# Current activation row moved from SBUF to two PSUM banks, with the PEER query, score and table banks reassigned

A Trainium2 kernel in raw Bass, reviewed for correctness before it was run.

## The reference

~~~python
import jax, jax.numpy as jnp
from jax import lax
import numpy as np
D_MODEL = 1024
BATCH = 1
SEQ = 512
DEPTH = 1
GRID_W = 64
CTX_LEN = 256
D_CONV = 512
CONV_W = 3
D_RWKV = 512
HEAD_SIZE = 64
N_RWKV_HEADS = D_RWKV // HEAD_SIZE
D_MIX = D_CONV + D_RWKV
D_DECAY_LORA = 64
D_AAA_LORA = 64
D_GATE_LORA = 128
COL_SIZES = (D_CONV, D_CONV, D_CONV, D_RWKV, D_RWKV, D_RWKV, D_GATE_LORA, D_DECAY_LORA, D_DECAY_LORA, D_AAA_LORA, D_AAA_LORA)
COL_SPLITS = (512, 1024, 1536, 2048, 2560, 3072, 3200, 3264, 3328, 3392)
D_IN_PROJ = 3 * D_CONV + 3 * D_RWKV + D_GATE_LORA + 2 * D_DECAY_LORA + 2 * D_AAA_LORA
N_KEYS = 128
N_EXPERTS = N_KEYS * N_KEYS
PEER_HEADS = 8
PEER_TOPK = 16
D_QUERY = 256
D_HALF = D_QUERY // 2
PEER_CHUNK = 128
NORM_EPS = 1e-6
LNX_EPS = 64e-5
kernel_name = 'hybrid_conv_rwkv7_peer_dit_layer'
def _rmsnorm(x, g):
    xf = x.astype(jnp.float32)
    xf = xf * lax.rsqrt(jnp.mean(xf * xf, axis=-1, keepdims=True) + NORM_EPS)
    return xf.astype(x.dtype) * g
def _modulate(h, shift, scale):
    return h * (1 + scale) + shift
def _neighbours(z):
    pad = [(0, 0)] * (z.ndim - 2) + [(1, 1), (0, 0)]
    zp = jnp.pad(z, pad)
    return zp[..., :-2, :], zp[..., 2:, :]
def _conv3(z, w):
    prev, nxt = _neighbours(z)
    return w[0] * prev + w[1] * z + w[2] * nxt
def _token_shift(z, mu_prev, mu_next):
    prev, nxt = _neighbours(z)
    return z + mu_prev * (prev - z) + mu_next * (nxt - z)
def _wkv_scan(s0, r, w, k, v, kk, a, reverse):
    xs = tuple(jnp.moveaxis(z, 1, 0) for z in (r, w, k, v, kk, a))
    def step(s, inp):
        r_t, w_t, k_t, v_t, kk_t, a_t = inp
        sa = jnp.einsum('bhvk,bhk->bhv', s, kk_t)
        s = (s * w_t[:, :, None, :]
             - sa[..., :, None] * (kk_t * a_t)[:, :, None, :]
             + v_t[..., :, None] * k_t[:, :, None, :])
        return s, jnp.einsum('bhvk,bhk->bhv', s, r_t)
    s_fin, ys = lax.scan(step, s0, xs, reverse=reverse)
    return s_fin, jnp.moveaxis(ys, 0, 1)
def _token_mixer(h, s0_fwd, s0_bwd, on_grid, with_output, w_in, w_out, conv_w, tshift_mu,
                 decay_w0, decay_w2, iclr_a0, iclr_a2, gate_w2, k_k, k_a, r_k, lnx_g, lnx_b):
    bsz, length, _ = h.shape
    (xb, xc_gate, xc, r, k, v, g_lo, wf_lo, wb_lo, af_lo, ab_lo) = jnp.split(h @ w_in, COL_SPLITS, axis=-1)
    def heads(z):
        return z.astype(jnp.float32).reshape(bsz, length, N_RWKV_HEADS, HEAD_SIZE)
    r = _token_shift(r, tshift_mu[0, 0], tshift_mu[1, 0])
    k = _token_shift(k, tshift_mu[0, 1], tshift_mu[1, 1])
    v = _token_shift(v, tshift_mu[0, 2], tshift_mu[1, 2])
    r_h, k_h, v_h = heads(r), heads(k), heads(v)
    kk = k_h * k_k.astype(jnp.float32).reshape(N_RWKV_HEADS, HEAD_SIZE)
    kk = kk * lax.rsqrt(jnp.sum(kk * kk, axis=-1, keepdims=True) + 1e-12)
    k_a_h = k_a.astype(jnp.float32).reshape(N_RWKV_HEADS, HEAD_SIZE)
    finals, outs = [], []
    for d, (lo_w, lo_a, s0) in enumerate(((wf_lo, af_lo, s0_fwd), (wb_lo, ab_lo, s0_bwd))):
        logw = -jax.nn.softplus(-(decay_w0[d] + jnp.tanh(lo_w) @ decay_w2[d]).astype(jnp.float32)) - 0.5
        decay = heads(jnp.exp(-jnp.exp(logw)))
        a = heads(jax.nn.sigmoid(iclr_a0[d] + lo_a @ iclr_a2[d]))
        k_d = k_h * (1 + (a - 1) * k_a_h)
        s_fin, y_d = _wkv_scan(s0, r_h, decay, k_d, v_h, kk, a, reverse=(d == 1))
        finals.append(s_fin)
        outs.append(y_d)
    if not with_output:
        return None, finals[0], finals[1]
    y = outs[0] + outs[1]
    mu = jnp.mean(y, axis=-1, keepdims=True)
    var = jnp.mean(jnp.square(y - mu), axis=-1, keepdims=True)
    y = ((y - mu) * lax.rsqrt(var + LNX_EPS)).reshape(bsz, length, D_RWKV) * lnx_g + lnx_b
    bonus = jnp.sum(r_h * k_h * r_k.astype(jnp.float32), axis=-1, keepdims=True) * v_h
    y = (y + bonus.reshape(bsz, length, D_RWKV)).astype(h.dtype)
    y_rwkv = y * (jax.nn.sigmoid(g_lo) @ gate_w2)
    z = xc_gate * xc
    if on_grid:
        rows = length // GRID_W
        z = _conv3(z.reshape(bsz, rows, GRID_W, D_CONV), conv_w).reshape(bsz, length, D_CONV)
    else:
        z = _conv3(z, conv_w)
    y_conv = xb * z
    out = jnp.concatenate([y_conv, y_rwkv], axis=-1) @ w_out
    return out, finals[0], finals[1]
def _peer(h, wq, subkeys, u, v):
    bsz, length, dim = h.shape
    chunks = h.reshape(-1, PEER_CHUNK, dim)
    def chunk_fn(hc):
        q = (hc @ wq).reshape(PEER_CHUNK, PEER_HEADS, 2, D_HALF)
        s = jnp.einsum('chsd,hskd->chsk', q, subkeys)
        vals, idx = lax.top_k(s, PEER_TOPK)
        cand = vals[:, :, 0, :, None] + vals[:, :, 1, None, :]
        cand_idx = idx[:, :, 0, :, None] * N_KEYS + idx[:, :, 1, None, :]
        sc, pos = lax.top_k(cand.reshape(PEER_CHUNK, PEER_HEADS, PEER_TOPK * PEER_TOPK), PEER_TOPK)
        ex = jnp.take_along_axis(cand_idx.reshape(PEER_CHUNK, PEER_HEADS, PEER_TOPK * PEER_TOPK), pos, axis=-1)
        g = jax.nn.softmax(sc.astype(jnp.float32), axis=-1).astype(hc.dtype)
        act = jax.nn.gelu(jnp.einsum('chkd,cd->chk', u[ex], hc), approximate=False)
        return jnp.einsum('chk,chkd->cd', g * act, v[ex])
    return lax.map(chunk_fn, chunks).reshape(bsz, length, dim)
def setup_inputs(seed: int = 0) -> dict:
    key = jax.random.key(seed)
    ks = jax.random.split(key, 25)
    L, D = DEPTH, D_MODEL
    def nrm(k, shape, s):
        return jax.random.normal(k, shape, jnp.float32) * s
    return {
        'x': nrm(ks[0], (BATCH, SEQ, D), 1.0),
        'c': nrm(ks[1], (BATCH, D), 1.0),
        'ctx': nrm(ks[2], (BATCH, CTX_LEN, D), 1.0),
        'c_ctx': nrm(ks[3], (D,), 1.0),
        'w_mod': nrm(ks[4], (L, D, 6 * D), 0.5 * D ** -0.5),
        'b_mod': nrm(ks[5], (L, 6 * D), 0.01),
        'norm_gains': 1.0 + nrm(ks[6], (L, 4, D), 0.05),
        'w_in': nrm(ks[7], (L, D, D_IN_PROJ), D ** -0.5),
        'w_out': nrm(ks[8], (L, D_MIX, D), D_MIX ** -0.5),
        'conv_w': nrm(ks[9], (L, CONV_W, D_CONV), CONV_W ** -0.5),
        'tshift_mu': jax.random.uniform(ks[10], (L, 2, 3, D_RWKV), jnp.float32, 0.0, 0.5),
        'decay_w0': jax.random.uniform(ks[11], (L, 2, D_RWKV), jnp.float32, -6.0, 0.0),
        'decay_w2': nrm(ks[12], (L, 2, D_DECAY_LORA, D_RWKV), 0.5 * D_DECAY_LORA ** -0.5),
        'iclr_a0': nrm(ks[13], (L, 2, D_RWKV), 0.5),
        'iclr_a2': nrm(ks[14], (L, 2, D_AAA_LORA, D_RWKV), 0.5 * D_AAA_LORA ** -0.5),
        'gate_w2': nrm(ks[15], (L, D_GATE_LORA, D_RWKV), D_GATE_LORA ** -0.5),
        'k_k': 0.85 + nrm(ks[16], (L, D_RWKV), 0.05),
        'k_a': 1.0 + nrm(ks[17], (L, D_RWKV), 0.05),
        'r_k': nrm(ks[18], (L, N_RWKV_HEADS, HEAD_SIZE), 0.1),
        'lnx_g': 1.0 + nrm(ks[19], (L, D_RWKV), 0.05),
        'lnx_b': nrm(ks[20], (L, D_RWKV), 0.01),
        'peer_wq': nrm(ks[21], (L, D, PEER_HEADS * D_QUERY), D ** -0.5),
        'peer_subkeys': nrm(ks[22], (L, PEER_HEADS, 2, N_KEYS, D_HALF), D_HALF ** -0.5),
        'peer_u': nrm(ks[23], (L, N_EXPERTS, D), D ** -0.5),
        'peer_v': nrm(ks[24], (L, N_EXPERTS, D), D ** -0.5),
    }
def reference(x, c, ctx, c_ctx, w_mod, b_mod, norm_gains, w_in, w_out, conv_w, tshift_mu,
              decay_w0, decay_w2, iclr_a0, iclr_a2, gate_w2, k_k, k_a, r_k, lnx_g, lnx_b,
              peer_wq, peer_subkeys, peer_u, peer_v):
    bsz = x.shape[0]
    s_zero = jnp.zeros((bsz, N_RWKV_HEADS, HEAD_SIZE, HEAD_SIZE), jnp.float32)
    for l in range(DEPTH):
        last = l == DEPTH - 1
        mp = dict(w_in=w_in[l], w_out=w_out[l], conv_w=conv_w[l], tshift_mu=tshift_mu[l],
                  decay_w0=decay_w0[l], decay_w2=decay_w2[l], iclr_a0=iclr_a0[l], iclr_a2=iclr_a2[l],
                  gate_w2=gate_w2[l], k_k=k_k[l], k_a=k_a[l], r_k=r_k[l], lnx_g=lnx_g[l], lnx_b=lnx_b[l])
        ng = norm_gains[l]
        mod_lat = (jax.nn.silu(c) @ w_mod[l] + b_mod[l])[:, None, :]
        sh1, sc1, gt1, sh2, sc2, gt2 = jnp.split(mod_lat, 6, axis=-1)
        mod_ctx = jax.nn.silu(c_ctx) @ w_mod[l] + b_mod[l]
        csh1, csc1, cgt1, csh2, csc2, cgt2 = jnp.split(mod_ctx, 6, axis=-1)
        hc = _modulate(_rmsnorm(ctx, ng[0]), csh1, csc1)
        yc, st_fwd, st_bwd = _token_mixer(hc, s_zero, s_zero, False, not last, **mp)
        hx = _modulate(_rmsnorm(x, ng[0]), sh1, sc1)
        yx, _, _ = _token_mixer(hx, st_fwd, st_bwd, True, True, **mp)
        x = x + gt1 * _rmsnorm(yx, ng[1])
        if not last:
            ctx = ctx + cgt1 * _rmsnorm(yc, ng[1])
        hx = _modulate(_rmsnorm(x, ng[2]), sh2, sc2)
        x = x + gt2 * _rmsnorm(_peer(hx, peer_wq[l], peer_subkeys[l], peer_u[l], peer_v[l]), ng[3])
        if not last:
            hc = _modulate(_rmsnorm(ctx, ng[2]), csh2, csc2)
            ctx = ctx + cgt2 * _rmsnorm(_peer(hc, peer_wq[l], peer_subkeys[l], peer_u[l], peer_v[l]), ng[3])
    return x
_drawn_inputs = setup_inputs
def setup_inputs(seed=0):
    import zlib
    import numpy as np
    out = dict(_drawn_inputs(seed))
    spreads = {}
    factors = {'lnx_b': 5.396}
    for name, (base, spread) in spreads.items():
        noise = np.random.default_rng([zlib.crc32(name.encode()), seed]).standard_normal(out[name].shape)
        drawn = base * np.exp(spread * noise) if base else spread * noise
        out[name] = __import__('jax').numpy.asarray(drawn.astype(out[name].dtype))
    for name, factor in factors.items():
        out[name] = (out[name] * factor).astype(out[name].dtype)
    return out
~~~

## The kernel before

This version passed the check below.

Parts that the change does not touch are left out, as marked.

~~~python
import concourse.bass as bass
from concourse import mybir
from contextlib import ExitStack
F32 = mybir.dt.float32
U32 = mybir.dt.uint32
ALU = mybir.AluOpType
ACT = mybir.ActivationFunctionType
AX = mybir.AxisListType
P = 128
D = 1024
KT = D // P
T = 512
TC = 256
TT = T + TC
NT = T // P
NTC = TC // P
GRID = 64
DH = 64
PAIRS = 4
C = 64
NCH = TT // C
NXC = T // C
NB = 4
NORM_EPS = 1e-6
LNX_EPS = 64e-5
DECAY = 0.6065306597126334
HEADS = 8
KEYS = 128
TOPK = 16
ROWS = [(0, 1, 16), (1, 1, 8), (2, 1, 5), (3, 1, 4), (4, 1, 3), (5, 3, 2), (8, 8, 1)]
PAIR_STEPS = 40
NCAND = sum(m * w for _, m, w in ROWS)
(MP_R, MP_K, MP_V, MN_R, MN_K, MN_V, W0_F, W0_B, A0_F, A0_B, K_K, K_A, R_K, LNX_G, LNX_B,
 CV0, CV1, CV2) = range(18)
NPAR = 18
(C0_R, C0_K, C0_V, OMKA) = range(18, 22)
NPP = 22
LINKS = 14
SUB = 16
TRI = DH // SUB * (SUB * DH + SUB)
RING = 8
def layer(nc, x, c, ctx_in, c_ctx, w_mod, b_mod, norm_gains, w_in, w_out, conv_w, tshift_mu,
          decay_w0, decay_w2, iclr_a0, iclr_a2, gate_w2, k_k, k_a, r_k, lnx_g, lnx_b,
          peer_wq, peer_subkeys, peer_u, peer_v, out):
    with ExitStack() as stack:
        _layer(nc, stack, x, c, ctx_in, c_ctx, w_mod, b_mod, norm_gains, w_in, w_out, conv_w, tshift_mu,
               decay_w0, decay_w2, iclr_a0, iclr_a2, gate_w2, k_k, k_a, r_k, lnx_g, lnx_b,
               peer_wq, peer_subkeys, peer_u, peer_v, out)
def _layer(nc, stack, x, c, ctx_in, c_ctx, w_mod, b_mod, norm_gains, w_in, w_out, conv_w, tshift_mu,
           decay_w0, decay_w2, iclr_a0, iclr_a2, gate_w2, k_k, k_a, r_k, lnx_g, lnx_b,
           peer_wq, peer_subkeys, peer_u, peer_v, out):
    ARENA = 53120
    MOD = ARENA - 2048 - 7 * D
    arena = stack.enter_context(nc.sbuf_tensor("arena", [P, ARENA], F32))
    psum = [stack.enter_context(nc.psum_tensor(f"bank{i}", [P, 512], F32)) for i in range(8)]
    class Cut:
        def __init__(self, at, end=ARENA):
            self.at, self.end = at, end
        def __call__(self, *shape):
            n = 1
            for s in shape:
                n *= s
            a = arena[:, self.at:self.at + n]
            self.at += n
            assert self.at <= self.end, (self.at, self.end)
            if len(shape) == 2:
                a = a.rearrange("p (a b) -> p a b", b=shape[1])
            elif len(shape) == 3:
                a = a.rearrange("p (a b c) -> p a b c", b=shape[1], c=shape[2])
            elif len(shape) == 4:
                a = a.rearrange("p (a b c d) -> p a b c d", b=shape[1], c=shape[2], d=shape[3])
            return a
    def sem(name):
        return stack.enter_context(nc.semaphore(name))
# ... lines 75 to 82 left out
    eps = keep(4)
    silu_col = keep(KT, 2)
    yconv = keep(PAIRS, T)
    bonus = keep(PAIRS, T)
    gate = keep(PAIRS, T)
    pc_all = keep(2 * PAIRS, NCH)
    KEEP_END = keep.at
    cut = Cut(KEEP_END)
    hT = cut(KT, TT)
    wring = cut(3, KT, P)
    s3 = cut.at
    ctxn = cut(NTC, D)
    wm = cut(8, KT, 2 * P)
    prow = cut(P)
    prow2 = cut(P)
# ... lines 98 to 100 left out
    pcolA = cut(P)
    cc = cut(2, KT)
    ccs = cut(2, KT)
    ssq = cut(8)
    rstd = cut(8)
    tab = cut(KT, 2)
    assert cut.at <= ARENA - 2048
    cut = Cut(s3)
    lo_w = cut(TT)
# ... lines 110 to 135 left out
    CONV_BANKS = [(0, 2, 3), (5, 6, 7)]
# ... lines 137 to 139 left out
    CO, XO = 1, TC + 3
# ... lines 141 to 144 left out
    NBD = cut(2, NB, P)
    MBD0 = cut(2, NB, P)
    ZZ = cut(2, NB, P)
    XX = cut(2, NB, P)
    AA = cut(2, NB, P)
    ysum = cut(PAIRS, NXC, DH)
    BKTs, MBDs = [BKT0, cut(2, NB, P)], [MBD0, cut(2, NB, P)]
    LE = cut(3, 2, NB * P)
    LO = cut(3, 2, NB * P)
    QQ = cut(3, 2, NB * P)
    KVP = cut(3, 2, NB * P)
    SV = cut(3, 2, NB * P)
    RB = cut(2, P)
    TMPS = cut(2, P)
# ... lines 159 to 163 left out
    assert cut.at <= MOD
    cut = Cut(ARENA - 2048)
    msk_e = cut(2, P)
    msk_o = cut(2, P)
# ... lines 168 to 170 left out
    sub_ident = cut(SUB, SUB)
    cut = Cut(MOD, ARENA - 2048)
    wmr = cut(KT, 256)
    silb = cut(KT, P)
    rows = cut(4, D)
    g1row, sh2row, a2row, g2row = (rows[:, i, :] for i in range(4))
    cut = Cut(KEEP_END + 8192)
    H2N = cut(NT, D)
    SC = arena[:, KEEP_END:KEEP_END + (NT + 1) * 2048].rearrange("p (t h k) -> p t h k", h=2 * HEADS, k=KEYS)
    brow = arena[:, KEEP_END:KEEP_END + 7 * D]
    ysq = H2N.rearrange("p a b -> p (a b)")[:, 2048:4096].rearrange("p (a x v) -> p a x v", x=NXC, v=DH)
    assert cut.at == KEEP_END + 8192 + 4096
    h2T = cut(KT, T)
    YT = h2T.rearrange("p a b -> p (a b)").rearrange("p (i c) -> p i c", c=P)
    u_ring = cut(RING, D)
    v_ring = cut(RING, D)
    wo = u_ring
    wqA = v_ring.rearrange("p s (k n) -> p s k n", k=KT)
    square_dump5 = cut(D)
    stats5 = cut(96)
    yrw = arena[:, ARENA - 2048:].rearrange("p (a b) -> p a b", b=T)
    normed5 = arena[:, KEEP_END:KEEP_END + D]
    h2cur = arena[:, ARENA - 2048:ARENA - 1024]
    out_tile = arena[:, ARENA - 1024:]
    cut = Cut(cut.at, MOD + 6 * D)
    diag = cut(4, P)
    SCs = cut(2, 2, KEYS)
    scores_left = cut(2, KEYS)
    one_hot = cut(TOPK, NCAND)
    v16a = cut(TOPK)
    i16 = cut(2, TOPK)
    cand = cut(64)
    cand_left = cut(64)
    iot = cut(64)
    top = cut(TOPK)
    pos = cut(TOPK)
    idx = cut(4, TOPK)
    neg_largest = cut(2)
    prob = cut(TOPK)
    exp_sum = cut(2)
    softmax_w = cut(2, TOPK)
    acts = cut(2, TOPK)
    gelu_dot = cut(2, TOPK)
    expert_w = cut(2, TOPK)
    final_stats = cut(8)
    table_bank = psum[5]
    v16b = table_bank[:, 0:16]
    i16fb = table_bank[:, 16:32]
    posf = table_bank[:, 32:48]
    expert_f32 = table_bank[:, 48:64]
    cand_number = table_bank[:, 64:128]
    v16 = [v16a, v16b]
    square_dump = gate.rearrange("p a b -> p (a b)")[:, 0:512]
    wq2 = yconv.rearrange("p a b -> p (a b)").rearrange("p (s k n) -> p s k n", s=2, k=KT)
    skn = gate.rearrange("p a b -> p (a b)").rearrange("p (s n) -> p s n", n=P)
    skT = bonus.rearrange("p a b -> p (a b)").rearrange("p (s n) -> p s n", n=P)
    qT = arena[:, KEEP_END + 2048:KEEP_END + 3072].rearrange("p (s n) -> p s n", n=T)
    qB = gate.rearrange("p a b -> p (a b)")[:, 1024:1024 + 6 * P].rearrange("p (s n) -> p s n", n=3 * P)
    def v3(a):
        return a.rearrange("p (i c) -> p i c", c=P)
    bk_dram = nc.dram_tensor("bk_scratch", [2 * PAIRS, P, NCH * P], F32, kind="Internal").ap()
    kr_dram = nc.dram_tensor("kr_scratch", [2 * PAIRS, P, NCH * P], F32, kind="Internal").ap()
    vs_dram = nc.dram_tensor("vs_scratch", [PAIRS, P, NCH * P], F32, kind="Internal").ap()
    tri_dram = nc.dram_tensor("tri_scratch", [2 * 2 * NB * TRI], F32, kind="Internal").ap()
    inv_dram = nc.dram_tensor("inv_scratch", [2, 2 * NB * 8, SUB * SUB], F32, kind="Internal").ap()
# ... lines 236 to 319 left out
    subkeys_transposed = sem("subkeys_transposed")
    subkeys_moved = sem("subkeys_moved")
    queries_done = sem("queries")
    queries_moved = sem("queries_moved")
    scores_done = sem("scores")
    scores_moved = sem("scores_moved")
    late_queries = sem("late_queries")
    late_queries_moved = sem("late_queries_moved")
    late_scores_done = sem("late_scores")
    late_scores_moved = sem("late_scores_moved")
    iota_made = sem("iota_made")
    scores_staged = sem("scores_staged")
# ... lines 332 to 346 left out
    passed = sem("waits_passed")
    block = stack.enter_context(nc.Block())
    x_v = x[0].rearrange("(t p) d -> t p d", p=P)
    ctx_v = ctx_in[0].rearrange("(t p) d -> t p d", p=P)
    wmod_v = w_mod[0].rearrange("(p k) n -> p k n", k=KT)
    win_v = w_in[0].rearrange("(k p) n -> p k n", p=P)
    def credit(engine, semaphore, n):
# ... lines 354 to 358 left out
    ORDER = [[0, 1, 2], [0, 2, 1]]
    ITEMS = [[0, 1, 2, 3], [3, 2, 1, 0]]
    FP = {"bkT": 1, "vT": 2, "kv": 3, "ge": 4, "go": 5, "nT": 6}
    FS = {"bkT": 1, "vT": 2, "m": 3}
    FV = {"kv": 1, "ge": 2, "go": 3}
    BP = {"a0": 1, "z0": 2, "a1": 3, "t0": 4, "x1": 5, "q": 6}
    BS = {"x0": 1, "q": 2}
    BV = {"z": 1, "x": 2, "a0": 3, "z0": 4, "a1": 5, "x1": 6}
    NFP, NFS, NFV, NBP, NBS, NBV = (len(t) for t in (FP, FS, FV, BP, BS, BV))
    SUB_STEPS = 2 * (SUB - 2) + 2
    NBLK = 3 * PAIRS
# ... lines 370 to 372 left out
    MOD_BLOCKS = [[0], [1], [2, 3]]
    LOW, HIGH, ALL = slice(0, DH), slice(DH, P), slice(0, P)
# ... lines 375 to 503 left out
    def pool4(pool):
# ... lines 505 to 512 left out
        pool.wait_ge(n_zeroed, 6)
        nc.gpsimd.tensor_copy(silb, silu_col[:, :, 0:1].broadcast_to([P, KT, P])).then_inc(silu_spread, 1)
        S = slice(0, 8 * 2 * NB)
        inv, tri = sub_inv[S, 0], sub[S]
# ... lines 517 to 539 left out
    def scalar4(act):
# ... lines 541 to 563 left out
        def front_copies(p, b):
            n = 3 * p + b
            for d in range(2):
                act.wait_ge(front_products[d], NFP * n + FP["bkT"])
                if n >= 2:
                    act.wait_ge(back_products[d], NBP * (n - 2) + BP["q"])
                nc.scalar.activation(BKTs[n % 2][:, d], v3(W1[d][:, :]), ACT.Identity).then_inc(front_scalar[d], 1)
                act.wait_ge(front_products[d], NFP * n + FP["vT"])
                if p:
                    act.wait_ge(state_read[d], 12 * (p - 1) + 4 * b + 4)
                    act.wait_ge(state_written[d], 11 * (p - 1) + min(4 * b + 4, 11))
                nc.scalar.activation(v3(SV[:, b, d]), v3(W2[d][:, :]), ACT.Identity).then_inc(front_scalar[d], 1)
        def front_turned(p, b):
            n = 3 * p + b
            for d in range(1, -1, -1):
                act.wait_ge(front_products[d], NFP * n + FP["nT"])
                nc.scalar.activation(MBDs[n % 2][:, d], v3(W2[d][:, :]), ACT.Identity).then_inc(front_scalar[d], 1)
        def front(p, b):
            front_copies(p, b)
            front_turned(p, b)
        def do(p, b, nxt, chain):
# ... lines 585 to 597 left out
            for d in range(2):
                act.wait_ge(back_products[d], NBP * n + BP["t0"])
                nc.scalar.activation(XX[:, d], v3(W2[d][:, :]), ACT.Identity).then_inc(back_scalar[d], 1)
            if chain:
                chain_copies(chain, 2, 1)
# ... lines 603 to 606 left out
            for d in range(2):
                act.wait_ge(back_products[d], NBP * n + BP["q"])
                if p:
                    act.wait_ge(chunk_applied[d], 12 * (p - 1) + 4 * b + 4)
                nc.scalar.activation(v3(QQ[:, b, d]), v3(W2[d][:, :]), ACT.Identity).then_inc(back_scalar[d], 1)
            if chain:
                chain_copies(chain, 3, 1)
# ... lines 614 to 618 left out
    def vector4(dve):
        def split(cp, cb, i):
# ... lines 621 to 625 left out
            for d in range(2):
# ... lines 627 to 630 left out
                nc.vector.scalar_tensor_tensor(TMPS[:, d], v3(SV[:, cb, d])[:, ci], pc_all[:, 2 * cp + d, c:c + 1],
                                               v3(KVP[:, cb, d])[:, ci], ALU.mult, ALU.add).then_inc(state_decayed[d], 1)
        def advance(cp, cb, i):
            if (cb, i) == (2, 3):
# ... lines 635 to 654 left out
        def even_products(p, b):
            n = 3 * p + b
            BKT = BKTs[n % 2]
            for d in range(2):
# ... lines 659 to 667 left out
                nc.vector.tensor_tensor(BKT[LOW, d, :, DH:P], g[LOW, :, DH:P], bcast(msk_e[:, d], LOW, slice(DH, P)), ALU.mult)
                nc.vector.tensor_tensor(v3(LE[:, b, d])[HIGH], g[HIGH], bcast(msk_e[:, d], HIGH, ALL), ALU.mult).then_inc(front_vector[d], 1)
        def masked_odd(p, b):
            n = 3 * p + b
            BKT = BKTs[n % 2]
# ... lines 673 to 690 left out
        def do(p, b, nxt, chain):
# ... lines 692 to 708 left out
            for d in range(2):
                dve.wait_ge(back_products[d], NBP * n + BP["a0"])
                nc.vector.tensor_tensor(AA[:, d], v3(W1[d][:, :]), bcast(lvl[:, d, 0], ALL, ALL), ALU.mult).then_inc(back_vector[d], 1)
            if chain:
                advance(*chain, 1)
            for d in range(2):
                dve.wait_ge(back_products[d], NBP * n + BP["z0"])
                nc.vector.tensor_tensor(ZZ[:, d], v3(W2[d][:, :]), ZZ[:, d], ALU.add).then_inc(back_vector[d], 1)
            if chain:
                split(*chain, 2)
            for d in range(2):
                dve.wait_ge(back_products[d], NBP * n + BP["a1"])
                nc.vector.tensor_tensor(AA[:, d], v3(W1[d][:, :]), bcast(lvl[:, d, 1], ALL, ALL), ALU.mult).then_inc(back_vector[d], 1)
            if chain:
                advance(*chain, 2)
            for d in range(2):
                dve.wait_ge(back_products[d], NBP * n + BP["x1"])
                nc.vector.tensor_tensor(XX[:, d], v3(W1[d][:, :]), XX[:, d], ALU.add).then_inc(back_vector[d], 1)
            if chain:
                split(*chain, 3)
# ... lines 729 to 737 left out
    def tensor4(pe):
        def read_state(cp, cb, i):
            for d in range(2):
                ci = ITEMS[d][i]
                if i == 0:
                    pe.wait_ge(reads_loaded[d], 32 * (3 * cp + cb) + 32)
                if not (cb == 0 and i == 0):
                    pe.wait_ge(state_written[d], 11 * cp + 4 * cb + i)
                yc = 8 * cp + max(4 * (cb - 1) + i, 0)
                if yc:
                    pe.wait_ge(y_from_state[d], yc)
                if cp or cb or i:
                    pe.wait_ge(state_read_split[d], 12 * cp + 4 * cb + i)
                nc.tensor.matmul(C1[d][:, 0:DH], v3(LE[:, cb, d])[:, ci], v3(SV[:, cb, d])[:, ci, 0:DH], start=True, stop=True)
                nc.tensor.matmul(C1[d][:, DH:P], v3(LO[:, cb, d])[:, ci], v3(SV[:, cb, d])[:, ci, DH:P], start=True,
                                 stop=True).then_inc(state_read[d], 1)
        def apply_chunk(cp, cb, i):
            for d in range(2):
# ... lines 756 to 762 left out
                if cp or cb or i:
                    pe.wait_ge(state_written[d], 11 * cp + 4 * cb + i)
                nc.tensor.matmul(C2[d][:, 0:P], v3(QQ[:, cb, d])[:, ci], RB[:, d], start=True, stop=True).then_inc(chunk_applied[d], 1)
        def mod_row(p, j):
            if p == 0 and j == 0:
                pe.wait_ge(silu_spread, 1)
            if p or j >= 2:
# ... lines 770 to 777 left out
            pe.wait_ge(wmod_row_weights, 64 * p + 16 * j + 16)
            for k in range(KT):
                m = nc.tensor.matmul(C1[j % 2][:, P:P + 256], silb[:, k, :], wmr[:, k, :], start=k == 0, stop=k == KT - 1)
            m.then_inc(modulation_rows, 1)
        def four(f, s):
# ... lines 783 to 796 left out
        def key_values(p, b):
            n = 3 * p + b
            BKT = BKTs[n % 2]
            for d in range(2):
                pe.wait_ge(front_scalar[d], NFS * n + FS["vT"])
                four(lambda i: nc.tensor.matmul(W1[d][:, P * i:P * i + P], BKT[:, d, i], v3(SV[:, b, d])[:, i],
                                                start=True, stop=True), front_products[d])
                if n == 0 and d == 0:
                    pe.wait_ge(n_zeroed, 6)
                four(lambda i: nc.tensor.matmul(W2[d][:, P * i:P * i + P], BKs[:, d, i], KRx[:, d, i, 0],
# ... lines 807 to 823 left out
        def do(p, b, nxt, chain):
            n = 3 * p + b
            MBD, BKT = MBDs[n % 2], BKTs[n % 2]
# ... lines 827 to 878 left out
            for d in range(2):
                pe.wait_ge(back_vector[d], NBV * n + BV["x1"])
                four(lambda i: nc.tensor.matmul(W2[d][:, P * i:P * i + P], XX[:, d, i], BKT[:, d, i],
                                                start=True, stop=True), back_products[d])
            if chain:
                apply_chunk(*chain, 3)
        def tail():
            for i in range(NB):
                read_state(PAIRS - 1, 2, i)
                apply_chunk(PAIRS - 1, 2, i)
        steps4(front, do, tail)
    wout_v = w_out[0].rearrange("(k p) n -> p k n", p=P)
    wq_v = peer_wq[0].rearrange("(k p) n -> p k n", p=P)
    skey_v = peer_subkeys[0].rearrange("h s k d -> k (h s) d")
    HS = 2 * HEADS
    def sync5(sp):
        sp.wait_ge(y_summed, PAIRS)
        for i in range(2):
            sp.dma_start(wo[:, 4 * i:4 * i + 4], wout_v[:, 4 * i:4 * i + 4]).then_inc(wout_loaded[i], 16)
        sp.dma_start(brow[:, 0:4 * D], b_mod[0, 2 * D:6 * D].unsqueeze(0).broadcast_to([P, 4 * D])).then_inc(rows_loaded, 16)
        sp.dma_start(brow[:, 4 * D:7 * D], norm_gains[0, 1:4].rearrange("g d -> (g d)").unsqueeze(0)
                     .broadcast_to([P, 3 * D])).then_inc(rows_loaded, 16)
        for i in range(8):
            sp.dma_start(wqA[:, i], wq_v[:, :, P * i:P * i + P]).then_inc(wq_half_loaded[i // 4], 16)
        sp.wait_ge(y_gated, 2 * PAIRS)
        sp.dma_start(skn, skey_v).then_inc(subkeys_loaded, 16)
        for i in range(8, HS):
            if i % 4 == 0:
                sp.wait_ge(queries_done, i // 4 - 1)
            sp.dma_start(wqA[:, i % 8], wq_v[:, :, P * i:P * i + P]).then_inc(wq_half_loaded[i // 4 % 2], 16)
        sp.wait_ge(mixer_output, NT)
        for i in range(HS):
            if i >= 2:
                sp.wait_ge(late_queries, i - 1)
            sp.dma_start(wq2[:, i % 2], wq_v[:, :, P * i:P * i + P]).then_inc(wq_loaded[i % 2], 16)
    def pool5(pool):
        pool.wait_ge(y_summed, PAIRS)
        nc.gpsimd.memset(YT, 0.0).then_inc(y_transpose_zeroed, 1)
    def scalar5(act):
# ... lines 918 to 922 left out
        for p in range(PAIRS):
            for b in range(2):
                act.wait_ge(y_transposed, 2 * p + b + 1)
                bank = v3(psum[4 + (2 * p + b) % 4][:, :])
                for rows, cols in ((LOW, slice(DH, P)), (HIGH, slice(0, DH))):
                    o = yrw[rows, p, 256 * b:256 * b + 256].rearrange("p (i c) -> p i c", c=DH)
                    i = nc.scalar.activation(o, bank[rows, :, cols], ACT.Identity, bias=par[rows, p, LNX_B:LNX_B + 1],
                                             scale=par[rows, p, LNX_G:LNX_G + 1])
                i.then_inc(y_affine, 1)
# ... lines 932 to 935 left out
        def columns(t):
            for h in range(2):
                act.wait_ge(h2_transposed, 2 * t + h + 1)
                nc.scalar.activation(h2T[:, 4 * h:4 * h + 4, P * t:P * t + P], v3(psum[2 * t + h][:, :]),
                                     ACT.Identity).then_inc(h2_columns, 1)
        for t in range(NT):
# ... lines 942 to 947 left out
            if t >= 1:
                columns(t - 1)
            act.wait_ge(norm1_vector, 5 * t + 1)
            put(nc.scalar.activation(stats5[:, 80 + t:81 + t], stats5[:, 76 + t:77 + t], ACT.Sqrt, bias=eps[:, 0:1], scale=1.0 / D))
            act.wait_ge(norm1_vector, 5 * t + 4)
            act.wait_ge(norm1_scalar, n[0])
            put(nc.scalar.activation(square_dump5, xn[:, t, :], ACT.Square, accum_out=stats5[:, 84 + t:85 + t]))
            act.wait_ge(norm1_scalar, n[0])
            put(nc.scalar.activation(stats5[:, 88 + t:89 + t], stats5[:, 84 + t:85 + t], ACT.Sqrt, bias=eps[:, 0:1], scale=1.0 / D))
        act.wait_ge(rows_finished, 5)
        for b in range(4):
            act.wait_ge(subkeys_transposed, b + 1)
            nc.scalar.activation(skT[:, 4 * b:4 * b + 4], v3(psum[b][:, :]), ACT.Identity).then_inc(subkeys_moved, 1)
        for b in range(4):
            act.wait_ge(queries_done, b + 1)
            nc.scalar.activation(qT[:, b % 2], psum[4 - 2 * (b % 2)][:, :], ACT.Identity).then_inc(queries_moved, 1)
            act.wait_ge(scores_done, b + 1)
            nc.scalar.activation(SC[:, 0, 4 * b:4 * b + 4], v3(psum[b % 2][:, :]), ACT.Identity).then_inc(scores_moved, 1)
            if b == 0:
                act.wait_ge(scores_moved, 1)
                act.wait_ge(h2_rows, 2 * NT)
                for h in range(2):
                    nc.scalar.activation(SCs[:, h], SC[:, 0, 2 * h:2 * h + 2, :], ACT.Identity).then_inc(scores_staged, 1)
            if b == 1:
                nc.scalar.activation(h2cur, H2N[:, 0, :], ACT.Identity).then_inc(h2_current, 1)
                act.wait_ge(experts_chosen, 1)
                nc.scalar.activation(prob, top, ACT.Exp, bias=neg_largest[:, 0:1], accum_out=exp_sum[:, 0:1]).then_inc(probabilities_raised, 1)
        columns(NT - 1)
    def vector5(dve):
        n = [0]
        def put(i):
            n[0] += 1
            i.then_inc(head_norm_vector, 1)
# ... lines 981 to 1030 left out
    def tensor5(pe):
        def project_out(t, ks):
            for k in ks:
                a = (yconv if k < PAIRS else yrw)[:, k % PAIRS, P * t:P * t + P]
                for h in range(2):
                    m = nc.tensor.matmul(psum[2 * t + h][:, :], a, wo[:, k, 512 * h:512 * h + 512],
                                         start=k == 0, stop=k == KT - 1)
            return m
        for d in range(2):
            pe.wait_ge(back_vector[d], NBV * NBLK)
# ... lines 1041 to 1059 left out
        pe.wait_ge(wout_loaded[1], 16)
        pe.wait_ge(y_gated, 2 * PAIRS)
        for t in range(NT):
            project_out(t, range(4 if t < 2 else 0, KT)).then_inc(mixer_output, 1)
            if t:
                columns(t - 1)
        pe.wait_ge(subkeys_loaded, 16)
        pe.wait_ge(h2_columns, 4)
        for b in range(4):
            for i in range(4):
                m = nc.tensor.transpose(psum[b][:, P * i:P * i + P], skn[:, 4 * b + i], ident)
            m.then_inc(subkeys_transposed, 1)
        def queries(b):
            pe.wait_ge(wq_half_loaded[b % 2], 64 * (b // 2 + 1))
            if b >= 2:
                pe.wait_ge(queries_moved, b - 1)
            elif b:
                pe.wait_ge(subkeys_moved, 3)
            else:
                pe.wait_ge(h2_columns, 6)
            for i in range(4):
                for k in range(KT):
                    m = nc.tensor.matmul(psum[4 - 2 * (b % 2)][:, P * i:P * i + P], wqA[:, 4 * (b % 2) + i, k, :], h2T[:, k, 0:P],
                                         start=k == 0, stop=k == KT - 1)
            m.then_inc(queries_done, 1)
        def scores(b):
            pe.wait_ge(subkeys_moved, 4)
            pe.wait_ge(queries_moved, b + 1)
            if b >= 2:
                pe.wait_ge(scores_moved, b - 1)
            for i in range(4):
                m = nc.tensor.matmul(psum[b % 2][:, P * i:P * i + P], qT[:, b % 2, P * i:P * i + P], skT[:, 4 * b + i],
                                     start=True, stop=True)
            m.then_inc(scores_done, 1)
        for b in range(4):
            queries(b)
            scores(b)
        columns(NT - 1)
    PO = [psum[6], psum[7]]
    NSL = TOPK
    out_v = out[0].rearrange("(t p) d -> t p d", p=P)
    def tiles6(engine, body, tail):
        body(0, True)
        with engine.Fori(1, NT) as t:
            body(t, False)
        tail()
    def sync6(sp):
# ... lines 1107 to 1110 left out
    def pool6(pool):
# ... lines 1112 to 1114 left out
        def gather(kind, g, hi, j, first):
            ring, table, sems, used = [(u_ring, peer_u[0], u_rows, dots), (v_ring, peer_v[0], v_rows, experts_added)][kind]
            if not (first and hi == 0 and j < RING):
                pool.wait_ge(used, NSL * g + j + 1 - RING)
            apart(pool)
# ... lines 1120 to 1122 left out
        def body(t, first):
            for h in range(HEADS):
                g = t * HEADS + h
                pool.wait_ge(experts_chosen, g + 1)
                for j in range(NSL):
                    gather(0, g, h, j, first)
                    if h:
                        if first and h == 1 and j == 0:
                            pool.wait_ge(queries_done, 4)
                        gather(1, g - 1, h - 1, j, first)
# ... lines 1133 to 1138 left out
    def scalar6(act):
        def stage_scores(t, h):
            g = t * HEADS + h
            nc.scalar.activation(SCs[:, h % 2], SC[:, t, 2 * h:2 * h + 2, :], ACT.Identity).then_inc(scores_staged, 1)
        def diags(g, hp):
            for j in range(NSL):
                if not (isinstance(g, int) and g == 0 and j < 4):
                    act.wait_ge(experts_added, NSL * g + j - 3)
                nc.scalar.activation(diag[:, j % 4], ident, ACT.Identity, scale=expert_w[:, hp % 2, j:j + 1]).then_inc(weight_diagonals, 1)
        def exps(g):
            act.wait_ge(experts_chosen, g + 1)
            act.wait_ge(probabilities, 2 * g)
            nc.scalar.activation(prob, top, ACT.Exp, bias=neg_largest[:, 0:1], accum_out=exp_sum[:, 0:1]).then_inc(probabilities_raised, 1)
        def finish(t):
            act.wait_ge(experts_added, NSL * HEADS * (t + 1))
            act.wait_ge(final_vector, 4 * t + 4)
            nc.scalar.activation(square_dump[:, 0:512], PO[0][:, :], ACT.Square, accum_out=final_stats[:, 0:1]).then_inc(final_scalar, 1)
            act.wait_ge(final_scalar, 3 * t + 1)
            nc.scalar.activation(square_dump[:, 0:512], PO[1][:, :], ACT.Square, accum_out=final_stats[:, 1:2]).then_inc(final_scalar, 1)
            act.wait_ge(final_vector, 4 * t + 5)
            nc.scalar.activation(final_stats[:, 3:4], final_stats[:, 2:3], ACT.Sqrt, bias=eps[:, 0:1], scale=1.0 / D).then_inc(final_scalar, 1)
        def late_scores(h):
            for a in range(2):
                act.wait_ge(late_queries, 2 * h + a + 1)
                nc.scalar.activation(qB[:, a], psum[2 + a][:, 0:3 * P], ACT.Identity).then_inc(late_queries_moved, 1)
            for a in range(2):
                act.wait_ge(late_scores_done, 2 * h + a + 1)
                nc.scalar.activation(SC[:, 1:NT, 2 * h + a, :], v3(psum[a][:, 0:3 * P]), ACT.Identity).then_inc(late_scores_moved, 1)
        def body(t, first):
            for h in range(HEADS):
                g = t * HEADS + h
                if h == 0 and not first:
                    act.wait_ge(dots, NSL * g)
                    nc.scalar.activation(h2cur, H2N[:, t, :], ACT.Identity).then_inc(h2_current, 1)
                if first:
                    late_scores(h)
                    if h == HEADS - 2:
                        act.wait_ge(late_scores_moved, 4)
                act.wait_ge(experts_chosen, g + 1)
                if h < HEADS - 2:
                    stage_scores(t, h + 2)
                else:
                    stage_scores(t + 1, h + 2 - HEADS)
                if h or not first:
# ... lines 1183 to 1186 left out
                nc.scalar.activation(gelu_dot[:, h % 2], acts[:, h % 2], ACT.Gelu).then_inc(gelus, 1)
                if h == 0 and not first:
                    finish(t - 1)
        def tail():
# ... lines 1191 to 1195 left out
    def vector6(dve):
        NL = LINKS
# ... lines 1198 to 1336 left out
        def body(t, first):
            for h in range(HEADS):
# ... lines 1339 to 1343 left out
                for j in range(NSL):
# ... lines 1345 to 1347 left out
                    dve.wait_ge(u_rows[j % RING], 32 * g + 16 * (j // RING) + 16)
                    nc.vector.tensor_tensor_reduce(u_ring[:, j % RING, :], u_ring[:, j % RING, :], h2cur, 1.0, 0.0, ALU.mult, ALU.add,
                                                   acts[:, h % 2, j:j + 1]).then_inc(dots, 1)
                dve.wait_ge(gelus, g + 1)
                if h >= 2 or not first:
                    dve.wait_ge(weight_diagonals, NSL * (g - 1))
                nc.vector.tensor_tensor(expert_w[:, h % 2], gelu_dot[:, h % 2], softmax_w[:, h % 2], ALU.mult).then_inc(expert_weights, 1)
                if h == 0 and not first:
                    finish(t - 1)
        tiles6(dve, body, lambda: finish(NT - 1))
    def tensor6(pe):
        def experts(g, hp, first):
            for j in range(NSL):
                pe.wait_ge(weight_diagonals, NSL * g + j + 1)
                pe.wait_ge(v_rows[j % RING], 32 * g + 16 * (j // RING) + 16)
                for h in range(2):
                    m = nc.tensor.matmul(PO[h][:, :], diag[:, j % 4], v_ring[:, j % RING, 512 * h:512 * h + 512],
                                         start=hp == 0 and j == 0, stop=hp == HEADS - 1 and j == NSL - 1)
                m.then_inc(experts_added, 1)
        def late_scores(h):
            for a in range(2):
                i = 2 * h + a
                pe.wait_ge(wq_loaded[a], 16 * h + 16)
                if h:
                    pe.wait_ge(late_queries_moved, i - 1)
                for k in range(KT):
                    m = nc.tensor.matmul(psum[2 + a][:, 0:3 * P], wq2[:, a, k, :], h2T[:, k, P:T], start=k == 0, stop=k == KT - 1)
                m.then_inc(late_queries, 1)
            for a in range(2):
                i = 2 * h + a
                pe.wait_ge(late_queries_moved, i + 1)
                if h:
                    pe.wait_ge(late_scores_moved, i - 1)
                else:
                    pe.wait_ge(scores_moved, 4)
                for t in range(3):
                    m = nc.tensor.matmul(psum[a][:, P * t:P * t + P], qB[:, a, P * t:P * t + P], skT[:, i],
                                         start=True, stop=True)
                m.then_inc(late_scores_done, 1)
        pe.wait_ge(h2_columns, 2 * NT)
        def body(t, first):
            for h in range(HEADS):
                g = t * HEADS + h
                if first:
                    late_scores(h)
                if h:
                    if h == 1 and not first:
                        pe.wait_ge(final_vector, 4 * t + 4)
                    experts(g - 1, h - 1, first)
                elif not first:
                    experts(g - 1, HEADS - 1, False)
        tiles6(pe, body, lambda: experts(NT * HEADS - 1, HEADS - 1, False))
# ... lines 1400 to 1403 left out
    def _(sp):
        sp.dma_start(cc[:, 0, :], c[0].rearrange("(p k) -> p k", k=KT)).then_inc(cond_loaded, 16)
        sp.dma_start(cc[:, 1, :], c_ctx.rearrange("(p k) -> p k", k=KT)).then_inc(cond_loaded, 16)
        for i in range(8):
            sp.dma_start(wm[:, i], wmod_v[:, :, 256 * i:256 * i + 256]).then_inc(wmod_loaded[i // 2], 16)
# ... lines 1409 to 1498 left out
    def _(act):
# ... lines 1500 to 1502 left out
        for i in range(NTC + NT):
            if i < NTC:
                act.wait_ge(context_loaded, 16 * NTC)
                src = ctxn[:, i, :]
            else:
                act.wait_ge(latents_loaded[(i - NTC) // 2], 32)
                src = xn[:, i - NTC, :]
# ... lines 1510 to 1518 left out
        for t in range(NTC + NT):
            which = 1 if t < NTC else 0
            act.wait_ge(rows_transposed, 2 * t + 1)
            for k in range(4):
# ... lines 1523 to 1534 left out
        def pair(p, first):
            def aux(d, which):
                act.wait_ge(aux_products, 7 * p + [[1, 2], [4, 6]][d][which])
                if which == 0 and (d or not first):
                    act.wait_ge(decay_sums, 2 * p + d)
                if which == 1 and not first:
# ... lines 1541 to 1599 left out
    def _(dve):
# ... lines 1601 to 1722 left out
        with dve.Fori(0, PAIRS // 2) as qq:
            for e in range(2):
# ... lines 1725 to 1729 left out
                dve.wait_ge(projections_made, 3 * q + 3 * PAIRS + 5)
                nc.vector.tensor_tensor(t2[:, 0:T], conv_in[e], psum[banks[1]][:, 0:T], ALU.mult).then_inc(conv_steps, 1)
                dve.wait_ge(conv_steps, 4 * q + 9)
                nc.vector.tensor_scalar(cs[:, 0:T], t2[:, 0:T], pp[:, CV1:CV1 + 1], None, ALU.mult).then_inc(conv_steps, 1)
# ... lines 1734 to 1741 left out
                dve.wait_ge(projections_made, 3 * q + 3 * PAIRS + 6)
                nc.vector.tensor_tensor(yconv[:, q, :], psum[banks[2]][:, 0:T], cs[:, 0:T], ALU.mult).then_inc(stage3_vector_done, 1)
        for stage in later_stages["vector"]:
            stage(dve)
# ... lines 1746 to 1835 left out
_INS = ['x', 'c', 'ctx', 'c_ctx', 'w_mod', 'b_mod', 'norm_gains', 'w_in', 'w_out', 'conv_w', 'tshift_mu',
        'decay_w0', 'decay_w2', 'iclr_a0', 'iclr_a2', 'gate_w2', 'k_k', 'k_a', 'r_k', 'lnx_g', 'lnx_b',
        'peer_wq', 'peer_subkeys', 'peer_u', 'peer_v']
_OUTS = [((1, 512, 1024), 'float32')]
def kernel(**inputs):
# ... lines 1841 to 1846 left out
    for name in _INS:
# ... lines 1848 to 1851 left out
        args.append(nc.dram_tensor(f"in_{name}_dram", a.shape, _mybir.dt.from_np(a.dtype), kind="ExternalInput").ap())
    for i, (shape, dtype) in enumerate(_OUTS):
        dt = _mybir.dt.from_np(_np.dtype(dtype))
        args.append(nc.dram_tensor(f"out_{i}_dram", shape, dt, kind="ExternalOutput").ap())
# ... lines 1856 to 1860 left out
~~~

## The change

The row block that every expert dot product multiplies against, `h2cur`, moves from SBUF into PSUM banks 4 and 5, so that the Vector engine's dot products take only one operand from SBUF. To make room, PSUM becomes a single tensor sliced into eight banks, and the top-k scratch `table_bank` moves to bank 3. The query and score matmuls of the first tile and of the late tiles then rotate over banks 0 to 2, with their waits rewritten for the new reuse distances.

~~~diff
--- before.py
+++ after.py
@@ -51,9 +51,10 @@
            peer_wq, peer_subkeys, peer_u, peer_v, out):
     ARENA = 53120
     MOD = ARENA - 2048 - 7 * D
     arena = stack.enter_context(nc.sbuf_tensor("arena", [P, ARENA], F32))
-    psum = [stack.enter_context(nc.psum_tensor(f"bank{i}", [P, 512], F32)) for i in range(8)]
+    psum_all = stack.enter_context(nc.psum_tensor("banks", [P, 8 * 512], F32))
+    psum = [psum_all[:, 512 * i:512 * i + 512] for i in range(8)]
     class Cut:
         def __init__(self, at, end=ARENA):
             self.at, self.end = at, end
         def __call__(self, *shape):
@@ -189,9 +190,9 @@
     square_dump5 = cut(D)
     stats5 = cut(96)
     yrw = arena[:, ARENA - 2048:].rearrange("p (a b) -> p a b", b=T)
     normed5 = arena[:, KEEP_END:KEEP_END + D]
-    h2cur = arena[:, ARENA - 2048:ARENA - 1024]
+    h2cur = psum_all[:, 4 * 512:6 * 512]
     out_tile = arena[:, ARENA - 1024:]
     cut = Cut(cut.at, MOD + 6 * D)
     diag = cut(4, P)
     SCs = cut(2, 2, KEYS)
@@ -212,9 +213,9 @@
     acts = cut(2, TOPK)
     gelu_dot = cut(2, TOPK)
     expert_w = cut(2, TOPK)
     final_stats = cut(8)
-    table_bank = psum[5]
+    table_bank = psum[3]
     v16b = table_bank[:, 0:16]
     i16fb = table_bank[:, 16:32]
     posf = table_bank[:, 32:48]
     expert_f32 = table_bank[:, 48:64]
@@ -890,8 +891,11 @@
     wout_v = w_out[0].rearrange("(k p) n -> p k n", p=P)
     wq_v = peer_wq[0].rearrange("(k p) n -> p k n", p=P)
     skey_v = peer_subkeys[0].rearrange("h s k d -> k (h s) d")
     HS = 2 * HEADS
+    QUERY_BANKS, SCORE_BANKS = [0, 2, 1, 0], [1, 0, 2, 1]
+    def late_banks(h):
+        return [(4 * h + m) % 3 for m in (0, 1)], [(4 * h + m) % 3 for m in (2, 3)]
     def sync5(sp):
         sp.wait_ge(y_summed, PAIRS)
         for i in range(2):
             sp.dma_start(wo[:, 4 * i:4 * i + 4], wout_v[:, 4 * i:4 * i + 4]).then_inc(wout_loaded[i], 16)
@@ -959,11 +963,11 @@
             act.wait_ge(subkeys_transposed, b + 1)
             nc.scalar.activation(skT[:, 4 * b:4 * b + 4], v3(psum[b][:, :]), ACT.Identity).then_inc(subkeys_moved, 1)
         for b in range(4):
             act.wait_ge(queries_done, b + 1)
-            nc.scalar.activation(qT[:, b % 2], psum[4 - 2 * (b % 2)][:, :], ACT.Identity).then_inc(queries_moved, 1)
+            nc.scalar.activation(qT[:, b % 2], psum[QUERY_BANKS[b]][:, :], ACT.Identity).then_inc(queries_moved, 1)
             act.wait_ge(scores_done, b + 1)
-            nc.scalar.activation(SC[:, 0, 4 * b:4 * b + 4], v3(psum[b % 2][:, :]), ACT.Identity).then_inc(scores_moved, 1)
+            nc.scalar.activation(SC[:, 0, 4 * b:4 * b + 4], v3(psum[SCORE_BANKS[b]][:, :]), ACT.Identity).then_inc(scores_moved, 1)
             if b == 0:
                 act.wait_ge(scores_moved, 1)
                 act.wait_ge(h2_rows, 2 * NT)
                 for h in range(2):
@@ -1071,25 +1075,24 @@
             m.then_inc(subkeys_transposed, 1)
         def queries(b):
             pe.wait_ge(wq_half_loaded[b % 2], 64 * (b // 2 + 1))
             if b >= 2:
-                pe.wait_ge(queries_moved, b - 1)
+                pe.wait_ge(scores_moved, b - 1)
             elif b:
                 pe.wait_ge(subkeys_moved, 3)
             else:
                 pe.wait_ge(h2_columns, 6)
+                pe.wait_ge(subkeys_moved, 1)
             for i in range(4):
                 for k in range(KT):
-                    m = nc.tensor.matmul(psum[4 - 2 * (b % 2)][:, P * i:P * i + P], wqA[:, 4 * (b % 2) + i, k, :], h2T[:, k, 0:P],
+                    m = nc.tensor.matmul(psum[QUERY_BANKS[b]][:, P * i:P * i + P], wqA[:, 4 * (b % 2) + i, k, :], h2T[:, k, 0:P],
                                          start=k == 0, stop=k == KT - 1)
             m.then_inc(queries_done, 1)
         def scores(b):
             pe.wait_ge(subkeys_moved, 4)
             pe.wait_ge(queries_moved, b + 1)
-            if b >= 2:
-                pe.wait_ge(scores_moved, b - 1)
             for i in range(4):
-                m = nc.tensor.matmul(psum[b % 2][:, P * i:P * i + P], qT[:, b % 2, P * i:P * i + P], skT[:, 4 * b + i],
+                m = nc.tensor.matmul(psum[SCORE_BANKS[b]][:, P * i:P * i + P], qT[:, b % 2, P * i:P * i + P], skT[:, 4 * b + i],
                                      start=True, stop=True)
             m.then_inc(scores_done, 1)
         for b in range(4):
             queries(b)
@@ -1157,14 +1160,15 @@
             nc.scalar.activation(square_dump[:, 0:512], PO[1][:, :], ACT.Square, accum_out=final_stats[:, 1:2]).then_inc(final_scalar, 1)
             act.wait_ge(final_vector, 4 * t + 5)
             nc.scalar.activation(final_stats[:, 3:4], final_stats[:, 2:3], ACT.Sqrt, bias=eps[:, 0:1], scale=1.0 / D).then_inc(final_scalar, 1)
         def late_scores(h):
+            query_banks, score_banks = late_banks(h)
             for a in range(2):
                 act.wait_ge(late_queries, 2 * h + a + 1)
-                nc.scalar.activation(qB[:, a], psum[2 + a][:, 0:3 * P], ACT.Identity).then_inc(late_queries_moved, 1)
+                nc.scalar.activation(qB[:, a], psum[query_banks[a]][:, 0:3 * P], ACT.Identity).then_inc(late_queries_moved, 1)
             for a in range(2):
                 act.wait_ge(late_scores_done, 2 * h + a + 1)
-                nc.scalar.activation(SC[:, 1:NT, 2 * h + a, :], v3(psum[a][:, 0:3 * P]), ACT.Identity).then_inc(late_scores_moved, 1)
+                nc.scalar.activation(SC[:, 1:NT, 2 * h + a, :], v3(psum[score_banks[a]][:, 0:3 * P]), ACT.Identity).then_inc(late_scores_moved, 1)
         def body(t, first):
             for h in range(HEADS):
                 g = t * HEADS + h
                 if h == 0 and not first:
@@ -1364,25 +1368,29 @@
                     m = nc.tensor.matmul(PO[h][:, :], diag[:, j % 4], v_ring[:, j % RING, 512 * h:512 * h + 512],
                                          start=hp == 0 and j == 0, stop=hp == HEADS - 1 and j == NSL - 1)
                 m.then_inc(experts_added, 1)
         def late_scores(h):
+            query_banks, score_banks = late_banks(h)
             for a in range(2):
                 i = 2 * h + a
                 pe.wait_ge(wq_loaded[a], 16 * h + 16)
                 if h:
-                    pe.wait_ge(late_queries_moved, i - 1)
+                    if a == 0:
+                        pe.wait_ge(late_queries_moved, 2 * h)
+                    else:
+                        pe.wait_ge(late_scores_moved, 2 * h - 1)
+                else:
+                    pe.wait_ge(scores_moved, 4)
                 for k in range(KT):
-                    m = nc.tensor.matmul(psum[2 + a][:, 0:3 * P], wq2[:, a, k, :], h2T[:, k, P:T], start=k == 0, stop=k == KT - 1)
+                    m = nc.tensor.matmul(psum[query_banks[a]][:, 0:3 * P], wq2[:, a, k, :], h2T[:, k, P:T], start=k == 0, stop=k == KT - 1)
                 m.then_inc(late_queries, 1)
             for a in range(2):
                 i = 2 * h + a
                 pe.wait_ge(late_queries_moved, i + 1)
-                if h:
-                    pe.wait_ge(late_scores_moved, i - 1)
-                else:
-                    pe.wait_ge(scores_moved, 4)
+                if h and a == 0:
+                    pe.wait_ge(late_scores_moved, 2 * h)
                 for t in range(3):
-                    m = nc.tensor.matmul(psum[a][:, P * t:P * t + P], qB[:, a, P * t:P * t + P], skT[:, i],
+                    m = nc.tensor.matmul(psum[score_banks[a]][:, P * t:P * t + P], qB[:, a, P * t:P * t + P], skT[:, i],
                                          start=True, stop=True)
                 m.then_inc(late_scores_done, 1)
         pe.wait_ge(h2_columns, 2 * NT)
         def body(t, first):
~~~

## The check

The check is the build for the chip, then a run in the instruction-level simulator with its race detector on. The run must end, and the outputs must be finite and agree with the reference within bounds. The ways it can end:

A. it passes
B. a data race: two accesses to the same memory (SBUF, PSUM or DRAM) that nothing orders, a PSUM bank conflict among them
C. a semaphore race: a wait that different increments can meet, or an increment or clear that is not ordered with a wait and can change what the wait sees
D. deadlock or hang: instructions wait on each other for ever, whether the build finds the cycle, the simulator stops, or the run times out
E. NaN or inf turns up in an output or on the way
F. wrong values: finite, but they differ from the reference by more than the check allows
G. a read of memory that was never written or still holds another tile's data, or an access out of bounds
H. the build refuses the kernel: no space, an operand or instruction that the hardware rules do not allow, or a check of the builder such as low-precision accumulation
I. the chip stops the program with an error

## The review, before the run

**Bank map in stage 6.** Late queries and scores use `(4 * h + m) % 3`, so banks 0 to 2. The table is bank 3, `h2cur` is banks 4 and 5, and `PO` is banks 6 and 7. No two uses share a bank.

**First-tile rotation.** The order on the tensor engine is q0→0, s0→1, q1→2, s1→0, q2→1, s2→2, q3→0, s3→1. Before it, the subkey transposes fill banks 0 to 3.
- q0 in bank 0 needs the first subkey copy. The added `pe.wait_ge(subkeys_moved, 1)` gives it.
- s0 in bank 1 waits `subkeys_moved` 4. q1 in bank 2 waits 3.
- s1 reuses q0's bank and waits `queries_moved` 2, where 1 is needed.
- q2 reuses s0's bank with `scores_moved` 1. q3 reuses s1's bank with `scores_moved` 2. Both counts are exact.
- s2 and s3 reuse the banks of q1 and q2. They need `queries_moved` 2 and 3 and wait 3 and 4.

The wait removed from `scores` for b ≥ 2 is already made by `queries(b)`.

**Late rotation.** Each bank returns three steps later.
- Query (h,0) follows query (h-1,1), which needs `late_queries_moved` 2h; that is waited.
- Query (h,1) follows score (h-1,0), which needs `late_scores_moved` 2h-1; that is waited.
- Score (h,0) follows score (h-1,1), which needs 2h; that is waited under `if h and a == 0`.
- Score (h,1) follows query (h,0), which needs `late_queries_moved` 2h+1; 2h+2 is waited.
- At h = 0, `scores_moved` 4 frees banks 0 to 2. The second score reuses bank 0 after `late_queries_moved` 2.

`qB[:, a]` is rewritten only after the scalar engine has waited for the previous head's `late_scores_done`.

**h2cur in banks 4 and 5.** The last earlier users are the tile 2 projection, its transposes and the scalar engine's `columns(2)`. q0 waits `h2_columns` 6 and the scalar engine waits `queries_done`, so the first write at `b == 1` is ordered after them. The queries no longer touch bank 4. Later rewrites wait `dots, NSL * g`, which covers every dot of the previous tile. The final transposes, `columns(NT - 1)`, go to banks 6 and 7.

**Table in bank 3.** Its last other use is the fourth subkey transpose and its copy. A top-k step reads `SCs`, so it must follow `scores_staged`. That follows `scores_moved` 1, then `scores(0)`, then `subkeys_moved` 4. The chain is made of semaphores throughout. The exposure is a hidden write to `table_bank` at the start of the vector stage: the old bank 5 would have been free by then, while bank 3 might still hold subkeys. The names suggest per-head values: indices, positions, and the expert number of each candidate. `iot` is in SBUF. No early initialisation looks necessary.

**Deadlock.** The scalar engine blocks on `experts_chosen` 1 only after `scores_moved` 2. Head 0 needs only the scores of b = 0. The `scores_moved` 1 and 2 that q2 and q3 wait for themselves are raised before that block. `scores_moved` 4 precedes the scalar engine's last `columns`, which the tensor engine already awaited through `h2_columns` 8. All rewritten semaphores have one incrementing engine, in program order.

**Operand rules.** `tensor_tensor_reduce` now has one SBUF and one PSUM input. The Trainium skill's PSUM page allows one PSUM tensor input per Vector instruction. The 1024-column accesses cross two banks. The skill's advanced-details page says one instruction may read several PSUM banks, and its SBUF page reports Scalar and Vector float32 reads and writes that reach the next bank. Each matmul output stays within one 512-column slice. The bank slices are now access patterns, and the visible uses only slice or rearrange them.

**Numerics and initialisation.** The values are the same float32 ones, and `h2cur` is written before `h2_current` rises. Dropping its SBUF home leaves `out_tile` where it was.

**Least trust.** The unseen opening of `vector6`, with respect to bank 3, comes first. The builder's acceptance of a 16 KiB PSUM tensor and of a two-bank operand comes second.

Chances: A 0.84, B 0.05, C 0.01, D 0.015, E 0.005, F 0.015, G 0.01, H 0.05, I 0.005.

Forecast: A

## The result

The version passed the check. It also gave the right result on a Trainium2 chip.

## An earlier try

An earlier version of this change failed with a data race:

~~~text
PsumBankConflict: PSUM bank conflict (core 0): Activation READ(banks) and the earlier PE WRITE(banks) both use PSUM bank 2, partitions 0-31, and nothing orders them: the earlier instruction is PE instruction #2204 and engine Activation is only synchronized with PE instructions through #2174. Two engines may not access one 2048-byte PSUM bank within the same 32-partition quadrant at the same time, reads included and whether or not their bytes overlap (here partitions 0-127 on PE and 0-127 on Activation): the bank is one single-ported RAM per partition and the hardware does not arbitrate. On trn2 the NEFF runs to completion and NRT reports TRAINIUM_NC_ERROR_TYPE_PSUM_COLLISION (NRT_EXEC_COMPLETED_WITH_ERR, code 1004), a colliding read can return corrupted data and a colliding Activation or DVE write is mostly dropped; measured for every pairing of a PE write, an Activation read or write and a DVE read or write in one block, clean across quadrants and across banks. Order the two with a semaphore wait, or put them on different banks. (neuron-cc's scheduler fences such pairs, in a pass concourse does not run; Tile serializes the accesses to each PSUM bank.)
[cut]
~~~

From that version to this one:

~~~diff
--- before.py
+++ after.py
@@ -886,19 +886,19 @@
         def tail():
             for i in range(NB):
                 read_state(PAIRS - 1, 2, i)
                 apply_chunk(PAIRS - 1, 2, i)
         steps4(front, do, tail)
     wout_v = w_out[0].rearrange("(k p) n -> p k n", p=P)
     wq_v = peer_wq[0].rearrange("(k p) n -> p k n", p=P)
     skey_v = peer_subkeys[0].rearrange("h s k d -> k (h s) d")
     HS = 2 * HEADS
-    QUERY_BANKS, SCORE_BANKS = [2, 1, 0, 2], [0, 2, 1, 0]
+    QUERY_BANKS, SCORE_BANKS = [0, 2, 1, 0], [1, 0, 2, 1]
     def late_banks(h):
         return [(4 * h + m) % 3 for m in (0, 1)], [(4 * h + m) % 3 for m in (2, 3)]
     def sync5(sp):
         sp.wait_ge(y_summed, PAIRS)
         for i in range(2):
             sp.dma_start(wo[:, 4 * i:4 * i + 4], wout_v[:, 4 * i:4 * i + 4]).then_inc(wout_loaded[i], 16)
         sp.dma_start(brow[:, 0:4 * D], b_mod[0, 2 * D:6 * D].unsqueeze(0).broadcast_to([P, 4 * D])).then_inc(rows_loaded, 16)
         sp.dma_start(brow[:, 4 * D:7 * D], norm_gains[0, 1:4].rearrange("g d -> (g d)").unsqueeze(0)
                      .broadcast_to([P, 3 * D])).then_inc(rows_loaded, 16)
@@ -1075,18 +1075,19 @@
             m.then_inc(subkeys_transposed, 1)
         def queries(b):
             pe.wait_ge(wq_half_loaded[b % 2], 64 * (b // 2 + 1))
             if b >= 2:
                 pe.wait_ge(scores_moved, b - 1)
             elif b:
                 pe.wait_ge(subkeys_moved, 3)
             else:
                 pe.wait_ge(h2_columns, 6)
+                pe.wait_ge(subkeys_moved, 1)
             for i in range(4):
                 for k in range(KT):
                     m = nc.tensor.matmul(psum[QUERY_BANKS[b]][:, P * i:P * i + P], wqA[:, 4 * (b % 2) + i, k, :], h2T[:, k, 0:P],
                                          start=k == 0, stop=k == KT - 1)
             m.then_inc(queries_done, 1)
         def scores(b):
             pe.wait_ge(subkeys_moved, 4)
             pe.wait_ge(queries_moved, b + 1)
             for i in range(4):
~~~

## Which parts matter

Each of these was run through the same check:

- the change without its part at lines 963 to 1075 (from `nc.scalar.activation(qT[:, b % 2], psum[4 - 2 * (b % 2)][:, :], ACT.Id`) of the kernel before: failed with a data race ("PsumBankConflict: PSUM bank conflict (core 0): Activation READ(banks) and the earlier PE WRITE(banks) both use PSUM bank 1, partitions 0-31, and nothing orders them: the earlier instruction is PE instruction #2252 and engine Activation is only synchronized with PE instructions through #2250. Two engines may not access one 2048-byte PSUM bank within the same 32-partition quadrant at the same time, reads included and whether or not their bytes overlap (here partitions 0-127 on PE and 0-127 on Activation): the bank is one single-ported RAM per partition and")
- the change without its part at lines 1372 to 1384 (from `pe.wait_ge(late_queries_moved, i - 1)`) of the kernel before: failed with a data race ("PsumBankConflict: PSUM bank conflict (core 0): PE WRITE(banks) and the earlier DVE WRITE(banks) both use PSUM bank 3, partitions 0-31, and nothing orders them: the earlier instruction is DVE instruction #1077 and engine PE is only synchronized with DVE instructions through #1042. Two engines may not access one 2048-byte PSUM bank within the same 32-partition quadrant at the same time, reads included and whether or not their bytes overlap (here partitions 0-127 on DVE and 0-127 on PE): the bank is one single-ported RAM per partition and the hardware does ")

## Why

**First query batch.** PE's subkey transposes fill banks 0 to 3, and the Scalar engine empties them in that order with `nc.scalar.activation(skT[:, 4 * b:4 * b + 4], v3(psum[b][:, :]), ACT.Identity).then_inc(subkeys_moved, 1)`. Before the change the first batch went to bank 4, so `pe.wait_ge(h2_columns, 6)` was enough. The new batch goes to bank 0, and `pe.wait_ge(subkeys_moved, 1)` orders it after the copy out of that bank.

The earlier try shows the hazard at this place. It put the first batch in bank 2 without any `subkeys_moved` wait, and failed with a bank 2 conflict between a Scalar read and a PE write. Bank 0 without the wait was not run.

The instruction numbers agree. From the end of the third transpose group to the end of the second score batch there are 4 + 32 + 4 + 32 + 4 = 76 PE instructions, which is 2250 minus 2174, the two sync points in the messages. On that count #2204 lies among the 32 matmuls of the first query batch (#2179 to #2210), and the Scalar read is the third subkey copy.

**Rest of the first tile.** Both engines index `QUERY_BANKS` and `SCORE_BANKS`, so reader and writer name the same bank. The third query batch goes to bank 1, last used by the first score batch, whose copy is covered by `pe.wait_ge(scores_moved, b - 1)` at b = 2. The fourth goes to bank 0, covered by the same line at b = 3.

The run without the Scalar half left the second score copy reading bank 1. There PE's third query batch, which starts at #2251 on the count above, overwrote it: #2252 against a sync point of #2250. That part also held the new `scores_moved` wait. With the reverted banks the race would remain even under that wait, since the copy raises `scores_moved` to 2 and b = 2 waits for 1. So the run does not isolate the wait. The wait may even be redundant: `scores(b - 1)` has already waited for `queries_moved` to reach b, and the Scalar engine does the earlier score copy before that query copy. Leaving out only the wait was not run.

**Late tiles.** `late_banks` gives banks 0, 1 then 2, 0 for h = 0, and 1, 2 then 0, 1 for h = 1. Each bank returns after three steps. The two query batches therefore follow different copies and wait on different semaphores: `late_queries_moved, 2 * h` for a = 0 and `late_scores_moved, 2 * h - 1` for a = 1. Keeping the old `late_queries_moved, i - 1` at a = 1 would, at h = 1 at least, let PE write a bank that the Scalar engine may still be reading as scores; not run.

The run without the PE half restored `psum[2 + a]`, which includes bank 3. It raced with a Vector write there, which fits the moved `table_bank`. It shows that the queries, with the old waits, cannot stay in bank 3. It says nothing about the individual counts.

**h2cur in banks 4 and 5.** The Scalar engine's first write is ordered after its own copy of the third tile's transposes by semaphores: PE waits `h2_columns` 6 before the first query batch and the Scalar engine waits `queries_done`. No later matmul in the first-tile or late code uses those banks. Each rewrite waits `dots, NSL * g`, which is 128 × t, every dot of the earlier tiles. Had the query batches stayed on bank 4, the third one would have shared it with the first `h2cur` write; not run.

**Not settled.** The Vector code that writes the table and waits for `h2_current` is partly left out. Its ordering rests on the race detector's clean run.

## On a chip

The version also gave the right result on a Trainium2 chip, so correctness there rests on that reported run as well as on the simulator. By the PSUM page of the Trainium skill, near the edge of an overlap a colliding reader can get wrong data without the error being raised, so the case for ordering rests on the semaphores and the detector more than on one chip run. No timing is shown, so whether moving `h2cur` to PSUM speeds up the dot products stays open.

## The review in hindsight

The forecast was right. The deciding step was the first-tile rotation: "q0 in bank 0 needs the first subkey copy. The added `pe.wait_ge(subkeys_moved, 1)` gives it." That is the place where the earlier try failed, and the review paired the new bank with the one wait that covers it. The late rotation was also worked out bank by bank, with the right semaphore for each of the four steps.

The review's main doubt, an early write to bank 3 by the opening of `vector6`, was a fair one given the left-out lines. The clean race-detector run answers it. The build's acceptance of the single PSUM tensor and the two-bank operand was also confirmed.

One small gap: it called the `scores_moved` counts for the third and fourth query batches exact, without noting that the preceding `scores` call's `queries_moved` wait, with the Scalar engine's order, appears to imply them already. This does not affect the verdict.

## What to carry to other kernels

When a matmul output moves to another PSUM bank, find the last user of the new bank and check that the writer waits for that user; a wait that was complete for the old bank may not cover the new one. Change the bank on the writing and the reading engine together, since a run with only one side moved failed with a bank conflict. When a bank is handed to a new long-lived use, list every remaining reader and writer of it: restoring PE's old late query banks and waits collided with a Vector write in bank 3.
